# A change to a kernel

A Trainium2 kernel in raw Bass for eight cores. Each change is traced through the code before it is run; then its result is given, and at the end why.

## The inputs

From the reference program:

~~~python
D_MODEL = 1024
BATCH = 32
SEQ = 2048
DEPTH = 1
MIX_WIDTH = D_MODEL
POOL_WIDTH = MIX_WIDTH // 2
POOL_WINDOWS = (2, 4, 8, 16)
POOL_GROUPS = len(POOL_WINDOWS)
POOL_CH = POOL_WIDTH // POOL_GROUPS
SGU_WIDTH = MIX_WIDTH - POOL_WIDTH
SGU_HEADS = 4
SGU_HD = SGU_WIDTH // SGU_HEADS
CHUNK = 128
IN_COLS = POOL_WIDTH + 2 * SGU_WIDTH
D_FF = int(math.ceil((8 * D_MODEL / 3) / 256) * 256)
LN_EPS = 1e-5
DEEPNORM_ALPHA = float((2.0 * DEPTH) ** 0.25)
DEEPNORM_BETA = float((8.0 * DEPTH) ** -0.25)
kernel_name = "hybrid_pool_sgu_deepnorm_layer"
def setup_inputs(seed: int = 0) -> dict:
    key = jax.random.key(seed)
    ks = jax.random.split(key, 16)
    f32 = jnp.float32
    def nrm(k, shape, scale):
        return jax.random.normal(k, shape, f32) * scale
    return {
        "x": jax.random.normal(ks[0], (BATCH, SEQ, D_MODEL), f32),
        "w_in": nrm(ks[1], (DEPTH, D_MODEL, IN_COLS), D_MODEL ** -0.5),
        "pool_w": nrm(ks[2], (DEPTH, POOL_GROUPS, POOL_CH, POOL_CH), POOL_CH ** -0.5),
        "pool_scale": 1.0 + nrm(ks[3], (DEPTH, POOL_WIDTH), 0.1),
        "sgu_ln_g": 1.0 + nrm(ks[4], (DEPTH, SGU_WIDTH), 0.01),
        "sgu_ln_b": nrm(ks[5], (DEPTH, SGU_WIDTH), 0.01),
        "sgu_w": nrm(ks[6], (DEPTH, SGU_HEADS, CHUNK, CHUNK), CHUNK ** -0.5),
        "sgu_b": 1.0 + nrm(ks[7], (DEPTH, SGU_HEADS, CHUNK), 0.01),
        "w_out": nrm(ks[8], (DEPTH, MIX_WIDTH, D_MODEL), MIX_WIDTH ** -0.5 * DEEPNORM_BETA),
        "ln1_g": 1.0 + nrm(ks[9], (DEPTH, D_MODEL), 0.01),
        "ln1_b": nrm(ks[10], (DEPTH, D_MODEL), 0.01),
        "w_gate_up": nrm(ks[11], (DEPTH, D_MODEL, 2 * D_FF), D_MODEL ** -0.5),
        "w_down": nrm(ks[12], (DEPTH, D_FF, D_MODEL), D_FF ** -0.5 * DEEPNORM_BETA),
        "ln2_g": 1.0 + nrm(ks[13], (DEPTH, D_MODEL), 0.01),
        "ln2_b": nrm(ks[14], (DEPTH, D_MODEL), 0.01),
    }
~~~

## The kernel

This version passes the check below. Parts that the changes do not touch are left out, as marked.

~~~python
import numpy as np
from contextlib import ExitStack
import concourse.bass as bass
import concourse.mybir as mybir
from concourse.bass_utils import run_bass_kernel_spmd
F32 = mybir.dt.float32
F16 = mybir.dt.float16
AF = mybir.ActivationFunctionType
ALU = mybir.AluOpType
N_CORES = 8
D = 1024
SEQ = 2048
TOK = 4 * SEQ
T = 1024
NT = TOK // T
DFF = 2816
NJ = DFF // 128
NH = NJ // 2
ALPHA = float(2.0 ** 0.25)
# ... lines 20 to 25 left out
    def wait_ge(self, sem, value):
        if self.seen.get(sem.name, 0) < value:
            self.seen[sem.name] = value
            self.engine.wait_ge(sem, value)
SEMAPHORES = (
# ... lines 31 to 33 left out
    "dx1 dy1 dx2 dy2 do "
    "qset qhalo qpad qv1 qv2 qa1 qb1 qc1 qa2 qb2 qpr "
# ... lines 36 to 42 stand in the diff
GATE_UP_AT = {x: i + 1 for i, x in enumerate(GATE_UP)}
N_GU = len(GATE_UP)
GU_BLOCK = {1: 0, 2: 1, 6: 2, 5: 3, 7: 4, 4: 5, 3: 6}
GU_SIDE = {1: "B11", 2: "B21", 6: "T2", 5: "T1", 7: "T3", 4: "T4", 3: "B22"}
# ... lines 47 to 53 stand in the diff
KSPLIT = ((0, 2), (2, 4), (4, 6), (6, 8), (8, 10), (10, 11))
# ... lines 55 to 60 stand in the diff
    return PREP_BUF[:k].count(q)
def n_gu(t, name, j):
    return t * N_GU + GATE_UP_AT[(name, j)]
def n_dn(t, phase, i):
    return (phase * 8 + i + 1) if t == 0 else 96 + 28 * (t - 1) + phase * 4 + i + 1
def n_plain(chunk):
    return 16 * ((1 if chunk % 6 == 5 else 2) + (2 if chunk >= 7 else 0))
def n_dd(t, i):
# ... lines 69 to 74 stand in the diff
    at, had = {}, [0] * 7
    def put(key, slot):
# ... lines 77 to 82 stand in the diff
                put(("dn", t, i), (4 + i) % 7)
        if t + 1 < NT:
# ... lines 85 to 90 left out
CHUNK = chunk_table()
def build_nc():
    nc = bass.Bass("TRN2", target_bir_lowering=False)
    def din(name, shape):
        return nc.dram_tensor(name, list(shape), F32, kind="ExternalInput").ap()
    x_d = din("x", [TOK, D])
# ... lines 97 to 117 left out
    out_d = nc.dram_tensor("out", [TOK, D], F32, kind="ExternalOutput").ap()
# ... lines 119 to 122 left out
    with ExitStack() as es:
        def sb(name, shape, dt):
            return es.enter_context(nc.sbuf_tensor("sb_" + name, list(shape), dt))
        aR = sb("a", [128, 2 * NJ * 512], F16)
        hT = sb("hT", [128, 7 * 2048], F16)
        H = sb("h", [128, 12, D], F32)
        M = sb("mix", [128, 8, T], F16)
        XS = sb("xs", [128, 8192], F16)
# ... lines 131 to 137 left out
        ident = sb("ident", [128, 128], F16)
# ... lines 139 to 148 left out
        junk = sb("junk", [128, D], F16)
        ps = es.enter_context(nc.psum_tensor("ps", [128, 8, 512], F32))
        S = {n: es.enter_context(nc.semaphore("s_" + n)) for n in SEMAPHORES}
        def several(name, n):
            return [es.enter_context(nc.semaphore(f"s_{name}{i}")) for i in range(n)]
# ... lines 154 to 157 left out
        t_row, t_store = several("row", 12), several("store", 12)
        t_x = several("x", 2)
        t_prep, t_preps = several("prep", 3), several("preps", 3)
        def fv(region, byte_lo, n):
            return region[:, byte_lo // 2: byte_lo // 2 + 2 * n].bitcast(F32)
        def hv(region, byte_lo, n):
            return region[:, byte_lo // 2: byte_lo // 2 + n]
# ... lines 165 to 181 left out
        uv = hv(aR, U_O, 4 * T).rearrange("p (h t) -> p h t", h=4)
        zv = hv(aR, Z_O, 8 * 512).rearrange("p (b c) -> p b c", b=8)
# ... lines 184 to 189 stand in the diff
            return hTv(n).rearrange("p (k t) -> p k t", k=4)
        woutp = H[:, 10:12, :].rearrange("p a c -> p (a c)").bitcast(F16)
# ... lines 192 to 195 left out
        def col(r, c):
            return st[:, r, c:c + 1]
        def cols(r0, n, c):
# ... lines 199 to 209 stand in the diff
            return hv(aR, A_HALF + j * 1024, 512)
# ... lines 211 to 217 left out
        def pe_program(e):
            w = Once(e)
            def group(bank, pairs, start=True, stop=True):
                n = len(pairs)
                for i, (lhsT, rhs) in enumerate(pairs):
                    ins = e.matmul(ps[:, bank, :], lhsT=lhsT, rhs=rhs, start=start and i == 0,
                                   stop=stop and i == n - 1, skip_group_check=True)
                return ins
# ... lines 226 to 271 left out
            def u_stage(t, c, banks, free):
                for half in range(2):
                    q = 2 * c + half
# ... lines 275 to 289 stand in the diff
                p_stage(t)
                if t == 0:
                    for c in range(2):
                        u_stage(0, c, (2 * c, 2 * c + 1), [("ap", 2 * c + 1 + h) for h in range(2)])
                    setup()
                    u_stage(0, 2, (4, 5), (("afold", 8), ("afold", 1)))
# ... lines 296 to 307 stand in the diff
                w.wait_ge(S["tsb"], 16)
                for h in range(4):
                    ins = e.matmul(ps[:, 4, h * 128:(h + 1) * 128], lhsT=sb16[:, h * 128:(h + 1) * 128],
# ... lines 311 to 325 left out
            def gate(t, k, bank):
                half, h = k // 4, k % 4
                w.wait_ge(S["dzv"], 8 * t + 4 * half + 4)
                for q in range(4):
                    ins = e.matmul(ps[:, bank, q * 128:(q + 1) * 128],
                                   lhsT=zv[:, half * 4 + q, h * 128:(h + 1) * 128], rhs=wsT[:, h, :],
                                   start=True, stop=True, skip_group_check=True)
                ins.then_inc(S["pg"], 1)
# ... lines 334 to 342 stand in the diff
                        w.wait_ge(S["twouts"], 16)
                    else:
                        wv = []
                        for kh in range(2):
# ... lines 347 to 353 stand in the diff
                    elif t == 1:
                        w.wait_ge(S["ddn"], n_dd(0, 8 + (4, 5, 6, 7, 3, 0, 1, 2)[i]))
                    elif i < 4:
# ... lines 357 to 363 stand in the diff
                blk, side = GU_BLOCK[name], GU_SIDE[name]
# ... lines 365 to 373 left out
                elif side == "B21":
                    w.wait_ge(S["at"], 16 * t + 8)
                elif side == "B22":
                    w.wait_ge(S["at"], 16 * t + 16)
# ... lines 378 to 392 stand in the diff
                    w.wait_ge(S["as2"], NJ * t + j + 1)
                elif name == 3:
                    w.wait_ge(S["as4"], NJ * t + j + 1)
                elif name == 7:
# ... lines 397 to 403 stand in the diff
                wv = gblk(j, blk).rearrange("p (k f) -> p k f", k=4)
# ... lines 405 to 407 left out
            def gate_up(t):
                k = 0
                for n, (name, j) in enumerate(GATE_UP):
                    product(t, name, j)
                    c = j if name in (1, 2, 6) else j + 1
                    if n >= len(GATE_HEAD) and name in (2, 3) and t + 1 < NT and k < 8:
# ... lines 414 to 423 stand in the diff
                        down(t, n - (N_GU - 4))
                    elif c == NJ:
                        plain_down(n - (N_GU - 4))
            def plain_down(n):
                chunk, b = n // 8, n % 8
                dh, k0 = chunk // 6, (chunk % 6) * 2
# ... lines 430 to 452 left out
            def down(t, n):
# ... lines 454 to 467 left out
                elif phase == 1:
# ... lines 469 to 471 left out
                    w.wait_ge(S["da1"], NJ * (t + 1))
                elif phase == 2:
                    src = hv(aR, A11, NH * 512)
                    w.wait_ge(S["das"], 24 * base + 18)
# ... lines 476 to 482 stand in the diff
                elif phase == 5:
                    src = hv(aR, A22, NH * 512)
                    w.wait_ge(S["dm2"], NJ * (t + 1))
# ... lines 486 to 498 left out
            for k in range(8):
                w.wait_ge(S["afold" if k < 4 else "au"], k + 4 if k < 4 else k + 1)
                gate(0, k, k)
            out_stage(0)
# ... lines 503 to 517 stand in the diff
                w.wait_ge(S["pv"], 8 * t + b + 1)
# ... lines 519 to 521 left out
            def copy_p(t, q):
                g, half = q // 2, q % 2
                w.wait_ge(S["pp"], 8 * t + q + 1)
                e.activation(out=xp[:, g, 16 + half * 512:16 + half * 512 + 512], in_=ps[:, q, :],
                             func=AF.Copy).then_inc(S["ap"], 1)
            def gelu_u(t, q, bank):
                c, half = q // 2, q % 2
# ... lines 529 to 585 stand in the diff
                silu1(t, 0)
# ... lines 587 to 596 left out
                for c in range(3, NJ + 1):
# ... lines 598 to 600 left out
                    if c < NJ:
# ... lines 602 to 607 stand in the diff
                    gelu_v(t, b)
# ... lines 609 to 612 left out
                if t == 0:
                    for q in range(4):
                        gelu_u(0, q, q)
                    for i in range(8):
                        w.wait_ge(S["pset"], i + 2)
                        e.activation(out=fold[:, i * 512:(i + 1) * 512], in_=ps[:, (5 + i) % 8, :],
                                     func=AF.Copy).then_inc(S["afold"], 1)
                    for q in range(4, 8):
# ... lines 621 to 640 stand in the diff
            in_stage(0)
            out_stage(0)
# ... lines 643 to 648 stand in the diff
                    for i in range(4, 8):
# ... lines 650 to 664 stand in the diff
                return e.tensor_tensor(out=out, in0=in0, in1=in1, op=op)
# ... lines 666 to 705 left out
            def gate(t, k, bank):
# ... lines 707 to 715 left out
                w.wait_ge(S["au"], 8 * t + 2 * h + half + 1)
                tt(mixh(h, half), mixh(h, half), uv[:, h, half * 512:half * 512 + 512],
# ... lines 718 to 724 stand in the diff
                b = (4, 5, 6, 7, 0, 1, 2, 3)[i]
                if t == 0:
                    w.wait_ge(S["ddn"], 16)
                elif b >= 4:
                    w.wait_ge(S["ddn"], n_dd(t, 20 + b - 4))
                else:
                    w.wait_ge(S["ddn"], n_dd(t, 24 + b))
# ... lines 732 to 772 stand in the diff
# ... lines 773 to 781 left out
            def weight_sums(j):
# ... lines 783 to 788 left out
                tt(gblk(j, 2), gblk(j, 3), gblk(j, 0), ALU.subtract).then_inc(S["dsum"], 1)
                w.wait_ge(S["dsum"], n + 3)
                tt(gblk(j, 6), gblk(j, 1), gblk(j, 2), ALU.subtract).then_inc(S["dsum"], 1)
# ... lines 792 to 806 stand in the diff
                if j == 0 and t + 1 < NT:
# ... lines 808 to 822 stand in the diff
# ... lines 823 to 849 left out
# ... lines 850 to 856 stand in the diff
                    w.wait_ge(S["ddn"], n_dd(t, 4 * (phase - 1) + i if phase < 5 else 8 + i))
                ins = e.scalar_tensor_tensor(out=hh, in0=hh, scalar=ALPHA if first else 1.0, in1=ps[:, bank[i], :],
                                             op0=ALU.mult, op1=ALU.add,
                                             **({"accum_out": st[:, 16 + b, dh:dh + 1]} if last else {}))
                ins.then_inc(S["ddn"], 1)
# ... lines 862 to 889 left out
            def down(t):
# ... lines 891 to 912 left out
                for i in range(1, 4):
                    down_row(t, 1, i)
# ... lines 915 to 925 stand in the diff
                        if phase == 5:
                            mean2(t, i)
# ... lines 928 to 933 stand in the diff
                        mean2(t - 1, i)
                for i in range(16):
                    out_row(t, i)
                    if t and i < 4:
                        shift2(t - 1, i)
                    elif t and i in (5, 7, 9, 11):
                        gain2(t - 1, 4 + (i - 5) // 2)
                    if i >= 12:
                        mean1(t, i - 8)
                    elif 4 <= i < 8:
                        mean1(t, i - 4)
            def in_stage(t):
                for b in range(8):
                    v_stats(t, b)
                    if b % 2 == 1 and b > 1:
                        v_normal(t, b - 3)
                        v_normal(t, b - 2)
                    if t >= 2 and b in (5, 7):
                        shift2(t - 2, 4 + (b - 5) // 2)
                v_normal(t, 6)
                v_normal(t, 7)
                for i in range(6, 8):
                    if t >= 2:
                        shift2(t - 2, i)
                for g in range(4):
                    pool_scan(t, g)
                    pool_mix(t, g)
                    if t == 0 and g == 0:
                        setup_early()
                    if t == 0 and g == 1:
                        setup_bias()
# ... lines 965 to 969 left out
            for t in range(NT):
                gate_up(t)
                down(t)
                if t + 1 == NT:
# ... lines 974 to 977 left out
                    for i in range(4, 8):
# ... lines 979 to 990 stand in the diff
            def v_rstd(t, p):
# ... lines 992 to 998 left out
                e.tensor_tensor(out=c(9), in0=c(8), in1=nhalf[:, 0:2].rearrange("p (n o) -> p n o", o=1),
# ... lines 1000 to 1006 stand in the diff
                e.tensor_tensor(out=cols(r, 4, 5), in0=cols(r, 4, 4),
                                in1=nhalf[:, 0:4].rearrange("p (n o) -> p n o", o=1), op=ALU.pow).then_inc(S["qb1"], 1)
                w.wait_ge(S["qb1"], n)
                e.tensor_tensor(out=cols(r, 4, 6), in0=cols(r, 4, 2), in1=cols(r, 4, 5),
                                op=ALU.mult).then_inc(S["qc1"], 1)
# ... lines 1012 to 1018 stand in the diff
# ... lines 1019 to 1029 left out
            def in_stage(t):
                for p in range(4):
                    v_rstd(t, p)
                for g in range(4):
                    pads(t, g)
# ... lines 1035 to 1121 left out
            for t in range(NT):
                if t:
# ... lines 1124 to 1137 stand in the diff
                    for k in range(3):
# ... lines 1139 to 1145 left out
        def sp_program(e):
            w = Once(e)
            def load_rows(t, b):
# ... lines 1149 to 1154 stand in the diff
                    w.wait_ge(S["po"], 16)
                    w.wait_ge(S["tsout"], 16 * 4)
                else:
                    w.wait_ge(t_store[s], 16 * (t // 2))
                    if t == 2:
# ... lines 1160 to 1175 stand in the diff
                        if t + 1 < NT and CHUNK[("in", t + 1, i)][0] in COVER[s]:
# ... lines 1177 to 1187 left out
            def store_prep(k):
                q = PREP_BUF[k]
# ... lines 1190 to 1199 stand in the diff
                k0, k1 = KPARTS[c]
# ... lines 1201 to 1205 left out
            def load_out(t, n):
# ... lines 1207 to 1212 stand in the diff
                e.dma_start(out=rw(s), in_=scr_out[n]).then_inc(t_chunk[s], 16)
# ... lines 1214 to 1245 left out
            for t in range(NT):
                for j in range(NJ):
                    if t:
                        load_gate_up(t, j)
                    if t == 0:
# ... lines 1251 to 1257 stand in the diff
                            if PREP_AT[k] == j:
                                store_prep(k)
                if t == 1:
# ... lines 1261 to 1264 left out
                    for n in range(2, 4):
# ... lines 1266 to 1271 stand in the diff
                if t + 1 == NT:
# ... lines 1273 to 1328 left out
    wv = wi[:, :, 1024:1536].reshape(2, 4, 128, 512).transpose(0, 2, 1, 3).reshape(2, 128, 2048)
# ... lines 1330 to 1364 left out
~~~

## The check

Each version is built for the chip and then run in the instruction-level simulator with its race detector on. The run must end, and the outputs must be finite and agree with the reference within bounds. A version can fail by a data race, a semaphore race, a deadlock, NaN or inf, wrong values, a read of memory that it has not written, or a refusal by the build. The simulator fills memory that was never written with NaN and refuses most reads of bytes that still belong to an earlier tile.

## Change 1, to the kernel above

~~~diff
--- before.py
+++ after.py
@@ -36,7 +36,7 @@
     "tident tsmall tsb twoutp twouts tnorm "
     "tx00 tx01 tx1 tw0 tw1 tw2 tw3 tw4 tw5 tsin tsout"
 ).split()
-GATE_HEAD = ((1, 0), (2, 0), (1, 1), (2, 1), (6, 0), (6, 1), (5, 0), (7, 0), (1, 2), (3, 0), (4, 0), (2, 2),
+GATE_HEAD = ((1, 0), (2, 0), (1, 1), (2, 1), (1, 2), (6, 0), (6, 1), (5, 0), (7, 0), (3, 0), (4, 0), (2, 2),
              (5, 1), (7, 1), (6, 2), (3, 1), (4, 1))
 GATE_STEP = ((1, 0), (5, 1), (2, 0), (7, 1), (6, 0), (3, 1), (4, 1))
 GATE_UP = GATE_HEAD + tuple((p, c - d) for c in range(3, NJ + 1) for p, d in GATE_STEP if c - d < NJ)
@@ -47,7 +47,7 @@
 GU_SUM = {5: 1, 7: 2, 6: 3, 3: 4}
 HB = {"B11": 0, "B21": 1, "B22": 2, "T1": 3, "T2": 4, "T3": 5, "T4": 6}
 XB = (5, 6, 7, 4)
-TR_BANKS = (6, 7, 0, 4, 1, 3, 2, 5)
+TR_BANKS = ((0, 1, 2, 3), (5, 6, 3, 7))
 YB = (0, 1, 2, 3)
 PLAIN_BANKS = (5, 6, 7, 4, 0, 1, 2, 3)
 KPARTS = ((0, 4), (4, 8), (8, 11))
@@ -55,6 +55,9 @@
 COVER = {0: (0, 1), 1: (1, 2, 3), 2: (3, 4, 5), 3: (5, 6)}
 ENDS_ON = {0: 20, 1: 21, 2: 21, 3: 21, 4: 18, 5: 19, 6: 19}
 IN_ORDER = (0, 1, 4, 5, 2, 3)
+LAST = tuple(("dn", NT - 2, i) for i in range(9)) + tuple(("out", NT - 1, i) for i in range(4)) + tuple(
+    ("dn", NT - 2, i) for i in range(9, 21))
+LAST_SLOT = (4, 5, 6, 0, 1, 2, 3, 4, 5, 6, 0, 1, 2, 3, 0, 4, 5, 6, 1, 2, 3, 0, 4, 5, 6)
 PREP_BUF = (0, 1, 2, 0, 1, 2, 0, 1, 0, 1, 0)
 PREP_AT = (3, 5, 7, 9, 11, 13, 15, 17, 19)
 def n_prep(q, k):
@@ -69,6 +72,14 @@
     return i + 1 if t == 0 else 16 + 28 * (t - 1) + i + 1
 def n_q2(t, i):
     return 2 * t + i // 4 + 1 if t + 1 < NT or i < 4 else 2 * t + i - 2
+def n_sq1(t, b):
+    return 16 * t + b + 1 - (8 if t == NT - 1 else 0)
+def n_sq2(t, i):
+    return 16 * t + 9 + i + (8 if t == NT - 2 else 0)
+def out_at(t, i):
+    return (i // 8, i % 8) if t == NT - 1 else ((i // 4) % 2, i // 8 * 4 + i % 4)
+def out_bank(t, i):
+    return i % 4 if t == NT - 1 else i % 8
 def row_slot(t, b):
     return b if b >= 4 or t % 2 == 0 else 8 + b
 def chunk_table():
@@ -77,6 +88,10 @@
         had[slot] += 1
         at[key] = (slot, had[slot])
     for t in range(NT):
+        if t == NT - 2:
+            for key, slot in zip(LAST, LAST_SLOT):
+                put(key, slot)
+            continue
         n = 21 if t else 12
         if t:
             for i in range(21):
@@ -184,6 +199,11 @@
         z16 = [hv(aR, i * 2048, D) for i in range(4)] + [hv(hT, 24576, D), hv(hT, 26624, D),
                                                          hv(aR, A_HALF, D), hv(aR, A_HALF + 2048, D)]
         gv = [fv(hT, 12288 + i * 2048, 512) for i in range(4)]
+        M2 = M[:].rearrange("p a t -> p (a t)")
+        def zrow(t, b):
+            return hv(M2, b * 2048, D) if t == NT - 1 else z16[b]
+        def hrow(t, b):
+            return fv(XS, (b - 4) * 4096, D) if t == NT - 1 and b >= 4 else H[:, row_slot(t, b), :]
         def hTv(n, k0=0, k1=4):
             return hT[:, HB[n] * 2048 + k0 * 512: HB[n] * 2048 + k1 * 512]
         def h_side(n):
@@ -199,11 +219,12 @@
             return st[:, r0:r0 + n, c:c + 1]
         def row1(t, b):
             return (t % 2) * 8 + b
-        s1 = [fv(XS, q * 2048, 512) for q in range(2)]
-        s2 = [fv(XS, 4096 + q * 2048, 512) for q in range(2)]
-        s4 = [fv(XS, 8192 + q * 2048, 512) for q in range(2)]
-        l1 = [hv(XS, 12288 + q * 1024, 512) for q in range(2)]
-        l2 = [hv(XS, 14336 + q * 1024, 512) for q in range(2)]
+        def tmp(t):
+            r = M2 if t == NT - 1 else XS
+            return ([fv(r, q * 2048, 512) for q in range(2)], [fv(r, 4096 + q * 2048, 512) for q in range(2)],
+                    [fv(r, 8192 + q * 2048, 512) for q in range(2)], [hv(r, 12288 + q * 1024, 512) for q in range(2)],
+                    [hv(r, 14336 + q * 1024, 512) for q in range(2)])
+        TMP = [tmp(t) for t in range(NT)]
         def a1v(j):
             return hv(aR, j * 1024, 512)
         def a2v(j):
@@ -275,15 +296,15 @@
                     in_weights(t, 4 + c // 2)
                     w.wait_ge(S[free[half][0]], free[half][1])
                     channel_group(t, 4 + c // 2, c % 2, half, banks[half]).then_inc(S["pu"], 1)
-            def transposes(t, half, banks, free):
+            def transposes(t, half, free):
                 w.wait_ge(S["tident"], 16)
                 w.wait_ge(S["az"], 8 * t + 4 * half + 4)
                 for i, k in enumerate((0, 4, 1, 5, 2, 6, 3, 7)):
-                    w.wait_ge(S[free[i][0]], free[i][1])
-                    pv = ps[:, banks[i], :].bitcast(F16)
+                    w.wait_ge(S[free[i // 2][0]], free[i // 2][1])
+                    pv = ps[:, TR_BANKS[half][i // 2], :].bitcast(F16)[:, (i % 2) * 512:(i % 2) * 512 + 512]
                     for q in range(4):
-                        ins = e.transpose(pv[:, q * 128:(q + 1) * 128], z16[half * 4 + q][:, k * 128:(k + 1) * 128],
-                                          ident[:])
+                        ins = e.transpose(pv[:, q * 128:(q + 1) * 128],
+                                          zrow(t, half * 4 + q)[:, k * 128:(k + 1) * 128], ident[:])
                     ins.then_inc(S["pt"], 1)
             def in_stage(t):
                 v_stage(t)
@@ -296,12 +317,12 @@
                     u_stage(0, 3, (6, 7), (("afold", 2), ("afold", 3)))
                     return
                 p = t - 1
-                transposes(p, 0, range(8), [("ap", 8 * t + i + 1) for i in range(8)])
-                for c in range(3):
-                    u_stage(t, c, (2 * c, 2 * c + 1), [("at", 16 * p + 2 * c + 1 + h) for h in range(2)])
-                transposes(p, 1, TR_BANKS, [("at", 16 * p + 7), ("at", 16 * p + 8)]
-                           + [("au", 8 * t + i + 1) for i in TR_BANKS[2:]])
-                u_stage(t, 3, (6, 7), [("at", 16 * p + 9 + h) for h in range(2)])
+                transposes(p, 0, [("ap", 8 * t + i + 1) for i in range(4)])
+                u_stage(t, 0, (4, 5), [("ap", 8 * t + 5 + h) for h in range(2)])
+                u_stage(t, 1, (6, 7), [("ap", 8 * t + 7 + h) for h in range(2)])
+                u_stage(t, 2, (0, 1), [("at", 16 * p + 2 + 2 * h) for h in range(2)])
+                transposes(p, 1, [("au", 8 * t + 2), ("au", 8 * t + 3), ("at", 16 * p + 8), ("au", 8 * t + 4)])
+                u_stage(t, 3, (2, 4), [("at", 16 * p + 6), ("au", 8 * t + 1)])
             def setup():
                 w.wait_ge(S["ap"], 5)
                 w.wait_ge(S["dws"], 1)
@@ -334,9 +355,8 @@
             def out_stage(t):
                 w.wait_ge(S["dM"], 4 * t + 4)
                 for i in range(16):
-                    grp, dh, r = i // 8, (i // 4) % 2, i % 4
-                    b = grp * 4 + r
-                    w.wait_ge(S["dg2"], 8 * t + 4 * grp + 4)
+                    dh, b = out_at(t, i)
+                    w.wait_ge(S["dg2"], 8 * t + 4 * (b // 4) + 4)
                     if t == 0:
                         wv = [fold[:, dh * 2048:(dh + 1) * 2048], wouts[:, dh * 2048:(dh + 1) * 2048]]
                         w.wait_ge(S["afold"], 4 * dh + 4)
@@ -347,7 +367,11 @@
                             s, n = CHUNK[("out", t, dh * 2 + kh)]
                             w.wait_ge(t_chunk[s], 16 * n)
                             wv.append(rw(s))
-                    if i >= 8:
+                    if t == NT - 1 and i >= 4:
+                        w.wait_ge(S["do"], 16 * t + i - 3)
+                    elif t == NT - 1:
+                        w.wait_ge(S["ddn"], n_dd(t - 1, 4 + i))
+                    elif i >= 8:
                         w.wait_ge(S["do"], 16 * t + i - 7)
                     elif t == 0:
                         w.wait_ge(S["dg1"], i + 1)
@@ -357,7 +381,7 @@
                         w.wait_ge(S["ddn"], n_dd(t - 1, 20 + i))
                     else:
                         w.wait_ge(S["ddn"], n_dd(t - 1, 24 + (3, 0, 1, 2)[i - 4]))
-                    group(i % 8, [(M[:, k, b * 128:(b + 1) * 128], wv[k // 4][:, (k % 4) * 512:(k % 4) * 512 + 512])
+                    group(out_bank(t, i), [(M[:, k, b * 128:(b + 1) * 128], wv[k // 4][:, (k % 4) * 512:(k % 4) * 512 + 512])
                                   for k in range(8)]).then_inc(S["po"], 1)
             def product(t, name, j):
                 s, q = j % 4, 0 if name in (1, 2, 6) else 1
@@ -378,15 +402,19 @@
                 else:
                     w.wait_ge(S["dT"], 8 * t + {"T1": 3, "T2": 4, "T3": 7, "T4": 8}[side])
                 if name == 1:
-                    if j < 3:
-                        w.wait_ge(S["at"], 16 * t + 9 + TR_BANKS.index(j))
+                    if j < 3 and t + 1 == NT:
+                        w.wait_ge(S["at"], 16 * t + 2 * j + 2)
+                    elif j < 3:
+                        w.wait_ge(S["au"], 8 * (t + 1) + 5 + j)
                     else:
                         w.wait_ge(S["al2"], NJ * t + j - 2)
                 elif name == 2:
                     if j:
                         w.wait_ge(S["ds1"], NJ * t + j)
+                    elif t + 1 == NT:
+                        w.wait_ge(S["ddn"], n_dd(t - 1, 27))
                     else:
-                        w.wait_ge(S["at"], 16 * t + 9 + TR_BANKS.index(4))
+                        w.wait_ge(S["au"], 8 * (t + 2))
                 elif name == 6:
                     w.wait_ge(S["as1"], NJ * t + j + 1)
                 elif name == 5:
@@ -397,7 +425,7 @@
                     if j:
                         w.wait_ge(S["da1"], NJ * t + j)
                     else:
-                        w.wait_ge(S["at"], 16 * t + 9 + TR_BANKS.index(3))
+                        w.wait_ge(S["at"], 16 * t + 16)
                 else:
                     w.wait_ge(S["da2"], NJ * t + j + 1)
                 bank = 4 if name == 2 else 3 if name in (7, 4) else j % 3
@@ -414,10 +442,8 @@
                         bank = 5 + (7 - k) % 3
                         if k >= 3:
                             w.wait_ge(S["dg1"], 8 * (t + 1) + k - 2)
-                        elif bank == 5:
+                        else:
                             w.wait_ge(S["at"], 16 * t + 16)
-                        else:
-                            w.wait_ge(S["au"], 8 * (t + 2))
                         gate(t + 1, k, bank)
                         k += 1
                     if c == NJ and t:
@@ -476,7 +502,10 @@
                     w.wait_ge(S["ddn"], n_dd(t, i))
                 elif phase == 3:
                     src = hv(aR, A21, NH * 512)
-                    w.wait_ge(S["ddn"], n_dd(t, 4 + i))
+                    if t + 2 == NT:
+                        w.wait_ge(S["do"], 16 * (t + 1) + 13 + i)
+                    else:
+                        w.wait_ge(S["ddn"], n_dd(t, 4 + i))
                 elif phase == 4:
                     src = hv(hT, E1, NH * 512)
                     w.wait_ge(S["ddn"], n_dd(t, 8 + i))
@@ -503,15 +532,24 @@
             in_stage(1)
             for t in range(NT):
                 gate_up(t)
+                if t == NT - 2:
+                    for n in range(4, 20):
+                        down(t, n)
+                    out_stage(t + 1)
+                    for n in range(20, 34):
+                        down(t, n)
+                    transposes(t + 1, 0, [("ddn", n_dd(t, 20 + i)) for i in range(4)])
+                    down(t, 34)
+                    transposes(t + 1, 1, [("ddn", n_dd(t, 24)), ("ddn", n_dd(t, 25)), ("at", 16 * (t + 1) + 8),
+                                          ("ddn", n_dd(t, 26))])
+                    down(t, 35)
+                    continue
                 for n in range(4, 96 if t == 0 else 36):
                     (down if t else plain_down)(*((t, n) if t else (n,)))
                 if t + 1 < NT:
                     out_stage(t + 1)
                 if t + 2 < NT:
                     in_stage(t + 2)
-                elif t + 2 == NT:
-                    transposes(t + 1, 0, range(8), [("do", 16 * (t + 1) + 9 + i) for i in range(8)])
-                    transposes(t + 1, 1, TR_BANKS, [("at", 16 * (t + 1) + i + 1) for i in TR_BANKS])
         def act_program(e):
             w = Once(e)
             def gelu_v(t, b):
@@ -529,57 +567,60 @@
                 w.wait_ge(S["pu"], 8 * t + q + 1)
                 e.activation(out=uv[:, c, half * 512:half * 512 + 512], in_=ps[:, bank, :],
                              func=AF.Gelu).then_inc(S["au"], 1)
-            def evict_transposes(t, half, i, bank):
+            def evict_transposes(t, half, i):
                 k = (0, 4, 1, 5, 2, 6, 3, 7)[i]
                 n = ("B11", "T3")[half] if k < 4 else ("B21", "B22")[half]
+                pv = ps[:, TR_BANKS[half][i // 2], :].bitcast(F16)[:, (i % 2) * 512:(i % 2) * 512 + 512]
                 w.wait_ge(S["tsmall"], 16 * 9)
-                w.wait_ge(S["pt"], 16 * t + 8 * half + i + 1)
-                e.activation(out=hTv(n, k % 4, k % 4 + 1), in_=ps[:, bank, :].bitcast(F16)[:, 0:512], func=AF.Identity,
+                w.wait_ge(S["pt"], 16 * t + 8 * half + i // 2 * 2 + 2)
+                e.activation(out=hTv(n, k % 4, k % 4 + 1), in_=pv, func=AF.Identity,
                              scale=g1T[:, k:k + 1], bias=b1T[:, k:k + 1]).then_inc(S["at"], 1)
-            def square(slot, row, n):
+            def square(hb, row, n):
                 if n > 1:
                     w.wait_ge(S["aq"], n - 1)
-                e.activation(out=junk[:], in_=H[:, slot, :], func=AF.Square, bias=col(row, 2),
+                e.activation(out=junk[:], in_=hb, func=AF.Square, bias=col(row, 2),
                              accum_out=col(row, 3)).then_inc(S["aq"], 1)
             def square1(t, b):
                 w.wait_ge(S["dnm1"], 8 * t + b + 1)
-                square(row_slot(t, b), row1(t, b), 16 * t + b + 1)
+                square(hrow(t, b), row1(t, b), n_sq1(t, b))
             def square2(t, i):
                 b = (4, 5, 6, 7, 0, 1, 2, 3)[i]
                 w.wait_ge(S["dnm2"], 8 * t + i + 1)
-                square(row_slot(t, b), 16 + b, 16 * t + 8 + i + 1)
+                square(hrow(t, b), 16 + b, n_sq2(t, i))
             def normalise(t, b):
                 r = row1(t, b)
                 w.wait_ge(S["qc1"], 2 * t + b // 4 + 1)
                 if b == 4:
                     w.wait_ge(S["tsout"], 16 * 4)
-                e.activation(out=z16[b], in_=H[:, row_slot(t, b), :], func=AF.Identity, scale=col(r, 5),
+                if t == NT - 1:
+                    w.wait_ge(S["po"], 16 * NT)
+                e.activation(out=zrow(t, b), in_=hrow(t, b), func=AF.Identity, scale=col(r, 5),
                              bias=col(r, 6)).then_inc(S["az"], 1)
             def copy1(t, j):
                 w.wait_ge(S["pgu"], n_gu(t, 1, j))
                 if j == 0:
                     w.wait_ge(S["pu"], 8 * min(t + 2, NT))
-                e.activation(out=s1[j % 2], in_=ps[:, j % 3, :], func=AF.Copy).then_inc(S["as1"], 1)
+                e.activation(out=TMP[t][0][j % 2], in_=ps[:, j % 3, :], func=AF.Copy).then_inc(S["as1"], 1)
             def copy2(t, j):
                 w.wait_ge(S["pgu"], n_gu(t, 6, j))
                 if t or j > 1:
                     w.wait_ge(S["da1"], NJ * t + j - 1)
-                e.activation(out=s2[j % 2], in_=ps[:, j % 3, :], func=AF.Copy).then_inc(S["as2"], 1)
+                e.activation(out=TMP[t][1][j % 2], in_=ps[:, j % 3, :], func=AF.Copy).then_inc(S["as2"], 1)
             def copy4(t, j):
                 w.wait_ge(S["pgu"], n_gu(t, 5, j))
                 if t or j > 1:
                     w.wait_ge(S["da2"], NJ * t + j - 1)
-                e.activation(out=s4[j % 2], in_=ps[:, j % 3, :], func=AF.Copy).then_inc(S["as4"], 1)
+                e.activation(out=TMP[t][2][j % 2], in_=ps[:, j % 3, :], func=AF.Copy).then_inc(S["as4"], 1)
             def silu1(t, j):
                 w.wait_ge(S["ds1"], NJ * t + j + 1)
                 if t or j > 1:
                     w.wait_ge(S["dm1"], NJ * t + j - 1)
-                e.activation(out=l1[j % 2], in_=s1[j % 2], func=AF.Silu).then_inc(S["al1"], 1)
+                e.activation(out=TMP[t][3][j % 2], in_=TMP[t][0][j % 2], func=AF.Silu).then_inc(S["al1"], 1)
             def silu2(t, j):
                 w.wait_ge(S["pgu"], n_gu(t, 3, j))
                 if t or j > 1:
                     w.wait_ge(S["dm2"], NJ * t + j - 1)
-                e.activation(out=l2[j % 2], in_=ps[:, j % 3, :], func=AF.Silu).then_inc(S["al2"], 1)
+                e.activation(out=TMP[t][4][j % 2], in_=ps[:, j % 3, :], func=AF.Silu).then_inc(S["al2"], 1)
             def gate_up(t):
                 copy1(t, 0)
                 copy1(t, 1)
@@ -602,6 +643,8 @@
                         silu1(t, c)
                         copy2(t, c)
                     silu2(t, c - 1)
+                    if t == NT - 1 and c < 7:
+                        square2(t - 1, c + 1)
             def in_stage(t):
                 p = t - 1
                 for b in range(8):
@@ -621,20 +664,20 @@
                         gelu_u(0, q, q)
                     return
                 for i in range(8):
-                    evict_transposes(p, 0, i, i)
+                    evict_transposes(p, 0, i)
                 for q in range(6):
-                    gelu_u(t, q, q)
+                    gelu_u(t, q, (4, 5, 6, 7, 0, 1)[q])
                 for i in range(8):
                     if i in (4, 6):
-                        gelu_u(t, 4 + i // 2, 4 + i // 2)
-                    evict_transposes(p, 1, i, TR_BANKS[i])
+                        gelu_u(t, 4 + i // 2, 2 if i == 4 else 4)
+                    evict_transposes(p, 1, i)
             def out_stage(t):
                 if t:
                     for i in range(4, 8):
                         square2(t - 1, i)
                 for b in range(4):
                     square1(t, b)
-                for b in range(4 if t + 1 == NT else 3):
+                for b in range(3):
                     normalise(t, b)
                 for b in range(4, 8):
                     square1(t, b)
@@ -643,6 +686,17 @@
             in_stage(1)
             for t in range(NT):
                 gate_up(t)
+                if t == NT - 2:
+                    for b in range(8):
+                        square1(t + 1, b)
+                    for b in range(8):
+                        normalise(t + 1, b)
+                    for i in range(4):
+                        square2(t, i)
+                    for half in range(2):
+                        for i in range(8):
+                            evict_transposes(t + 1, half, i)
+                    continue
                 for i in range(4):
                     square2(t, i)
                 if t + 1 == NT:
@@ -650,15 +704,7 @@
                         square2(t, i)
                     break
                 out_stage(t + 1)
-                if t + 2 < NT:
-                    in_stage(t + 2)
-                else:
-                    for b in range(4, 8):
-                        normalise(t + 1, b)
-                    for i in range(8):
-                        evict_transposes(t + 1, 0, i, i)
-                    for i in range(8):
-                        evict_transposes(t + 1, 1, i, TR_BANKS[i])
+                in_stage(t + 2)
         def dve_program(e):
             w = Once(e)
             def tt(out, in0, in1, op):
@@ -718,7 +764,7 @@
                    ALU.mult).then_inc(S["dg2"], 1)
             def mean1(t, b):
                 r = row1(t, b)
-                w.wait_ge(S["do"], 16 * t + 8 * (b // 4) + b % 4 + 5)
+                w.wait_ge(S["do"], 16 * t + (8 + b if t == NT - 1 else 8 * (b // 4) + b % 4 + 4) + 1)
                 e.tensor_scalar(out=col(r, 2), in0=col(r, 0), scalar1=col(r, 1), scalar2=-1.0 / D, op0=ALU.add,
                                 op1=ALU.mult).then_inc(S["dnm1"], 1)
             def mean2(t, i):
@@ -732,41 +778,40 @@
                 e.tensor_scalar(out=col(16 + b, 2), in0=col(16 + b, 0), scalar1=col(16 + b, 1), scalar2=-1.0 / D,
                                 op0=ALU.add, op1=ALU.mult).then_inc(S["dnm2"], 1)
             def gain1(t, b):
-                hb, r = H[:, row_slot(t, b), :], row1(t, b)
+                hb, r = hrow(t, b), row1(t, b)
                 w.wait_ge(S["tnorm"], 16 * 4)
                 w.wait_ge(S["az"], 8 * t + b + 1)
                 e.scalar_tensor_tensor(out=hb, in0=hb, scalar=col(r, 2), in1=g1B[:], op0=ALU.add,
                                        op1=ALU.mult).then_inc(S["dx1"], 1)
             def shift1(t, b):
-                hb, r = H[:, row_slot(t, b), :], row1(t, b)
+                hb, r = hrow(t, b), row1(t, b)
                 w.wait_ge(S["tnorm"], 16 * 4)
                 w.wait_ge(S["dx1"], 8 * t + b + 1)
                 e.scalar_tensor_tensor(out=hb, in0=hb, scalar=col(r, 5), in1=b1B[:], op0=ALU.mult,
                                        op1=ALU.add).then_inc(S["dy1"], 1)
             def gain2(t, i):
                 b = (4, 5, 6, 7, 0, 1, 2, 3)[i]
-                hb = H[:, row_slot(t, b), :]
+                hb = hrow(t, b)
                 w.wait_ge(S["tnorm"], 16 * 4)
-                w.wait_ge(S["aq"], 16 * t + 8 + i + 1)
+                w.wait_ge(S["aq"], n_sq2(t, i))
                 e.scalar_tensor_tensor(out=hb, in0=hb, scalar=col(16 + b, 2), in1=g2B[:], op0=ALU.add,
                                        op1=ALU.mult).then_inc(S["dx2"], 1)
             def shift2(t, i):
                 b = (4, 5, 6, 7, 0, 1, 2, 3)[i]
-                hb = H[:, row_slot(t, b), :]
+                hb = hrow(t, b)
                 w.wait_ge(S["tnorm"], 16 * 4)
                 w.wait_ge(S["qb2"], n_q2(t, i))
                 w.wait_ge(S["dx2"], 8 * t + i + 1)
                 e.scalar_tensor_tensor(out=hb, in0=hb, scalar=col(16 + b, 5), in1=b2B[:], op0=ALU.mult,
                                        op1=ALU.add).then_inc(S["dy2"], 1)
             def out_row(t, i):
-                grp, dh, r = i // 8, (i // 4) % 2, i % 4
-                b = grp * 4 + r
+                dh, b = out_at(t, i)
                 s = row_slot(t, b)
-                hh = H[:, s, dh * 512:(dh + 1) * 512]
+                hh = hrow(t, b)[:, dh * 512:(dh + 1) * 512]
                 w.wait_ge(t_row[s], 16 * (t + 1 if b >= 4 else t // 2 + 1))
                 w.wait_ge(S["po"], 16 * t + i + 1)
                 rr = row1(t, b)
-                e.scalar_tensor_tensor(out=hh, in0=hh, scalar=ALPHA, in1=ps[:, i % 8, :], op0=ALU.mult, op1=ALU.add,
+                e.scalar_tensor_tensor(out=hh, in0=hh, scalar=ALPHA, in1=ps[:, out_bank(t, i), :], op0=ALU.mult, op1=ALU.add,
                                        accum_out=st[:, rr, dh:dh + 1]).then_inc(S["do"], 1)
             def operand_sums(t, lo, hi):
                 for n in range(lo, hi):
@@ -792,15 +837,15 @@
             def add1(t, j):
                 w.wait_ge(S["as1"], NJ * t + j + 1)
                 w.wait_ge(S["pgu"], n_gu(t, 2, j))
-                tt(s1[j % 2], ps[:, 4, :], s1[j % 2], ALU.add).then_inc(S["ds1"], 1)
+                tt(TMP[t][0][j % 2], ps[:, 4, :], TMP[t][0][j % 2], ALU.add).then_inc(S["ds1"], 1)
             def add2(t, j):
                 w.wait_ge(S["as4"], NJ * t + j + 1)
                 w.wait_ge(S["pgu"], n_gu(t, 7, j))
-                tt(a2v(j), ps[:, 3, :], s4[j % 2], ALU.add).then_inc(S["da2"], 1)
+                tt(a2v(j), ps[:, 3, :], TMP[t][2][j % 2], ALU.add).then_inc(S["da2"], 1)
             def times2(t, j):
                 w.wait_ge(S["da2"], NJ * t + j + 1)
                 w.wait_ge(S["al2"], NJ * t + j + 1)
-                tt(a2v(j), a2v(j), l2[j % 2], ALU.mult).then_inc(S["dm2"], 1)
+                tt(a2v(j), a2v(j), TMP[t][4][j % 2], ALU.mult).then_inc(S["dm2"], 1)
             def add_and_times1(t, j):
                 w.wait_ge(S["as2"], NJ * t + j + 1)
                 w.wait_ge(S["pgu"], n_gu(t, 4, j))
@@ -808,15 +853,20 @@
                     w.wait_ge(S["qhalo"], 4 * ((t + 1) // 2 + 1))
                 if t == 1 and j == 15:
                     w.wait_ge(t_preps[2], 16 * n_prep(2, NH))
-                tt(a1v(j), ps[:, 3, :], s2[j % 2], ALU.add).then_inc(S["da1"], 1)
+                tt(a1v(j), ps[:, 3, :], TMP[t][1][j % 2], ALU.add).then_inc(S["da1"], 1)
                 w.wait_ge(S["da1"], NJ * t + j + 1)
                 w.wait_ge(S["al1"], NJ * t + j + 1)
-                tt(a1v(j), a1v(j), l1[j % 2], ALU.mult).then_inc(S["dm1"], 1)
+                tt(a1v(j), a1v(j), TMP[t][3][j % 2], ALU.mult).then_inc(S["dm1"], 1)
             def aside(t, c, part):
                 if t == 0 and part == 0 and 3 <= c < NJ - 1:
                     weight_sums(c + 1)
                 if t + 1 < NT and 3 <= c < 7:
                     gate(t + 1, 2 * (c - 3) + part, 5 + (7 - 2 * (c - 3) - part) % 3)
+                elif t + 1 == NT and part == 0 and 3 <= c < 15:
+                    if c < 7:
+                        shift2(t - 1, c - 3)
+                    else:
+                        (gain2 if c < 11 else shift2)(t - 1, 4 + (c - 7) % 4)
                 elif part and t and 7 <= c < 23:
                     (gain1 if (c - 7) % 2 == 0 else shift1)(t, (c - 7) // 2)
             def gate_up(t):
@@ -850,7 +900,7 @@
             def down_row(t, phase, i):
                 b, dh, first, last, bank = ((i, 0, 1, 0, XB), (i, 0, 0, 1, YB), (4 + i, 0, 1, 0, XB), (4 + i, 1, 1, 0, YB),
                                             (4 + i, 1, 0, 1, XB), (4 + i, 0, 0, 1, YB), (i, 1, 1, 1, XB))[phase]
-                hh = H[:, row_slot(t, b), dh * 512:(dh + 1) * 512]
+                hh = hrow(t, b)[:, dh * 512:(dh + 1) * 512]
                 w.wait_ge(S["dy1"], 8 * t + b + 1)
                 w.wait_ge(S["pdn"], n_dn(t, phase, i))
                 if not first:
@@ -915,11 +965,21 @@
                 for i in range(4):
                     act_sum(t, 3, i)
                     down_row(t, 2, i)
-                for i in range(2):
-                    act_sum(t, 3, 4 + i)
-                    down_row(t, 3, i)
-                for i in range(2, 4):
-                    down_row(t, 3, i)
+                if t == NT - 2:
+                    for n in range(4, 6):
+                        act_sum(t, 3, n)
+                    for i in range(16):
+                        out_row(t + 1, i)
+                        if i >= 8:
+                            mean1(t + 1, i - 8)
+                    for i in range(4):
+                        down_row(t, 3, i)
+                else:
+                    for i in range(2):
+                        act_sum(t, 3, 4 + i)
+                        down_row(t, 3, i)
+                    for i in range(2, 4):
+                        down_row(t, 3, i)
                 for phase in range(4, 6):
                     for i in range(4):
                         down_row(t, phase, i)
@@ -928,6 +988,9 @@
                 for i in range(4):
                     gain2(t, i)
                     down_row(t, 6, i)
+                if t == NT - 2:
+                    for i in range(4, 8):
+                        mean2(t, i)
             def out_stage(t):
                 if t:
                     for i in range(4, 8):
@@ -979,12 +1042,9 @@
                         gain2(t, i)
                         shift2(t, i)
                     break
-                out_stage(t + 1)
                 if t + 2 < NT:
+                    out_stage(t + 1)
                     in_stage(t + 2)
-                else:
-                    for i in range(4, 8):
-                        shift2(t, i)
         def pool_program(e):
             w = Once(e)
             e.memset(nhalf[:], -0.5).then_inc(S["qset"], 1)
@@ -1000,7 +1060,7 @@
                                 op=ALU.pow).then_inc(S["qv2"], 1)
             def norm1(t, grp):
                 r, n = row1(t, 4 * grp), 2 * t + grp + 1
-                w.wait_ge(S["aq"], 16 * t + 4 * grp + 4)
+                w.wait_ge(S["aq"], n_sq1(t, 4 * grp + 3))
                 e.tensor_scalar(out=cols(r, 4, 4), in0=cols(r, 4, 3), scalar1=1.0 / D, scalar2=EPS, op0=ALU.mult,
                                 op1=ALU.add).then_inc(S["qa1"], 1)
                 w.wait_ge(S["qa1"], n)
@@ -1012,7 +1072,7 @@
             def norm2(t, i, n):
                 r = 16 + (4, 5, 6, 7, 0, 1, 2, 3)[i]
                 done = n_q2(t, i + n - 1)
-                w.wait_ge(S["aq"], 16 * t + 8 + i + n)
+                w.wait_ge(S["aq"], n_sq2(t, i + n - 1))
                 e.tensor_scalar(out=cols(r, n, 4), in0=cols(r, n, 3), scalar1=1.0 / D, scalar2=EPS, op0=ALU.mult,
                                 op1=ALU.add).then_inc(S["qa2"], 1)
                 w.wait_ge(S["qa2"], done)
@@ -1124,14 +1184,18 @@
                     if t + 2 < NT:
                         load_x(t + 2, 0)
                         load_x(t + 2, 1)
+                if t == NT - 2:
+                    norm1(t + 1, 0)
+                    norm1(t + 1, 1)
                 norm2(t, 0, 4)
                 if t + 1 == NT:
                     for i in range(4, 8):
                         norm2(t, i, 1)
                     break
                 norm2(t, 4, 4)
-                norm1(t + 1, 0)
-                norm1(t + 1, 1)
+                if t + 2 < NT:
+                    norm1(t + 1, 0)
+                    norm1(t + 1, 1)
                 if t + 2 < NT:
                     in_stage(t + 2)
                 if t == 0:
@@ -1149,6 +1213,9 @@
                 s = row_slot(t, b)
                 if t == 0:
                     w.wait_ge(S["pp"], b + 1)
+                elif t == NT - 1 and b >= 4:
+                    w.wait_ge(S["dm1"], NJ * t)
+                    w.wait_ge(S["dm2"], NJ * t)
                 elif b >= 4:
                     w.wait_ge(t_store[s], 16 * t)
                 elif t == 1:
@@ -1160,16 +1227,18 @@
                         w.wait_ge(t_preps[0], 16 * n_prep(0, NH))
                         w.wait_ge(t_preps[1], 16 * n_prep(1, NH))
                 r0 = t * T + b * 128
-                e.dma_start(out=H[:, s, :], in_=x_d[r0:r0 + 128, :]).then_inc(t_row[s], 16)
+                e.dma_start(out=hrow(t, b), in_=x_d[r0:r0 + 128, :]).then_inc(t_row[s], 16)
             def store_rows(t, i):
                 b = (4, 5, 6, 7, 0, 1, 2, 3)[i]
                 s, r0 = row_slot(t, b), t * T + b * 128
                 w.wait_ge(S["dy2"], 8 * t + i + 1)
-                e.dma_start(out=out_d[r0:r0 + 128, :], in_=H[:, s, :]).then_inc(t_store[s], 16)
+                e.dma_start(out=out_d[r0:r0 + 128, :], in_=hrow(t, b)).then_inc(t_store[s], 16)
             def load_gate_up(t, j):
                 s = j % 4
                 if j >= 4:
                     w.wait_ge(S["pgu"], n_gu(t, 4, j - 4))
+                elif t + 1 == NT:
+                    w.wait_ge(S["pdn"], n_dn(t - 1, 5 if s < 2 else 6, 3))
                 else:
                     w.wait_ge(S["po"], 16 * (t + 1))
                     for i in range(6):
@@ -1190,10 +1259,19 @@
                 w.wait_ge(S["qpr"], 4 * k + 4)
                 e.dma_start(out=scr_dn[:, :, k * 512:(k + 1) * 512].rearrange("i p c -> p i c"),
                             in_=prep_v(q, 0, 7).rearrange("p (i c) -> p i c", i=7)).then_inc(t_preps[q], 16)
+            def released(key):
+                at = LAST.index(key)
+                name, t, n = [k for k, s in zip(LAST[:at], LAST_SLOT) if s == LAST_SLOT[at]][-1]
+                if name == "dn":
+                    w.wait_ge(S["pdn"], n_dn(t, n // 3, 3))
+                else:
+                    w.wait_ge(S["po"], 16 * t + 8 * (n // 2) + 8)
             def load_down(t, n):
-                s = (4 + n) % 7
+                s = CHUNK[("dn", t, n)][0]
                 phase, c = n // 3, n % 3
-                if n < 7:
+                if t == NT - 2 and n >= 7:
+                    released(("dn", t, n))
+                elif n < 7:
                     w.wait_ge(S["pgu"], n_gu(t, 4, ENDS_ON[s]))
                 else:
                     w.wait_ge(S["pdn"], n_dn(t, (n - 7) // 3, 3))
@@ -1207,6 +1285,8 @@
                 s = CHUNK[("out", t, n)][0]
                 if t == 1:
                     w.wait_ge(S["pdn"], 8 * (5 + n) + 8)
+                elif t == NT - 1:
+                    released(("out", t, n))
                 else:
                     w.wait_ge(S["pdn"], n_dn(t - 1, (14 + n) // 3, 3))
                 w.wait_ge(S["tsout"], 16 * 4)
@@ -1251,7 +1331,9 @@
                         store_gate_up(j)
                     if j in (8, 9, 10, 11) and t + 1 < NT and t != 1:
                         load_rows(t + 1, j - 8)
-                    if t and j < 4:
+                    if t + 1 == NT and (7 <= j < 11 or 14 <= j < 18):
+                        store_rows(t - 1, j - 7 if j < 11 else j - 10)
+                    elif t and t + 1 < NT and j < 4:
                         store_rows(t - 1, 4 + j)
                     if t == 1:
                         for k in range(9):
@@ -1266,6 +1348,12 @@
                         load_down(1, n)
                     for b in range(4):
                         load_rows(2, b)
+                if t == NT - 2:
+                    for b in range(4, 8):
+                        load_rows(t + 1, b)
+                    for name, u, n in LAST:
+                        (load_down if name == "dn" else load_out)(u, n)
+                    continue
                 if t:
                     for n in range(4 if t == 1 else 0, 21):
                         load_down(t, n)
~~~

### Trace

1. Hunks in order.
 - GATE_HEAD moves (1, 2) ahead of (6, 0).
 - TR_BANKS becomes four banks per half.
 - LAST and LAST_SLOT give the weight ring (7 slots) a new order for t = NT-2 = 6 (NT = 8); chunk_table uses them.
 - n_sq1, n_sq2, out_at, out_bank renumber `aq` for t = 6 and 7, and `do` and the out banks for t = 7.
 - zrow and hrow put z of tile 7 in M and its rows 4..7 in XS; TMP moves the temporaries of t = 7 to M.
 - PE: transposes, in_stage, out_stage, product and gate waits change; for t = 6, out_stage(7) goes between downs 19 and 20, and transposes go around down 34.
 - ACT, DVE and Pool are reordered for t = 6 and 7.
 - SP: load_rows(7, b >= 4) waits `dm1`, `dm2`; `released`, load_out, store_rows(6) change; a new t = 6 block ends in `continue`.

2. GATE_HEAD. Name 1 uses bank j % 3, so (1, 2) writes bank 2 and (6, 0) writes bank 0. (6, 0) still waits `as1`, and (1, 2) waits `au >= 8 * (t + 1) + 7`. That is gelu q = 6, which reads bank 2 under the new u_stage(t, 3, (2, 4)). Closed.

3. Two transposes in one bank: `(i % 2) * 512` f16 gives 2 × 1024 B = 2048 B, one bank. Could ACT read the bank while PE writes its second half? evict_transposes waits `16 * t + 8 * half + i // 2 * 2 + 2`, so both are done. They accumulate nothing, and the Trainium skill's PSUM page says a 2-byte transpose overwrites; 512 elements at an even start keep pairs aligned.

4. in_stage bank hand-over. Half 0 takes banks 0..3 after `ap` 8t+1..4. u q = 0..3 takes 4..7 after `ap` 8t+5..8. q = 4, 5 take 0, 1 after `at` 16p+2 and 16p+4. Half 1 takes 5, 6, 3, 7 after `au` 8t+2, `au` 8t+3, `at` 16p+8, `au` 8t+4. q = 6, 7 take 2, 4 after `at` 16p+6 and `au` 8t+1. The gelu banks (4, 5, 6, 7, 0, 1), 2, 4 agree. For gate banks 5..7, `at >= 16 * t + 16` covers half 1.

5. The `aq` count. Tile 5 square2 ends at 96, and square1(6) takes 97..104. n_sq1(7, b) = 105..112; n_sq2(6, 0..3) = 113..116; square2(6, 4..7) in gate_up(7) takes 117..120; n_sq2(7, 0) = 121. This matches ACT's order.

6. Out banks at t = 7. Rows i < 4 take bank i after `n_dd(6, 4 + i)`, which is phase 1 in YB. Later rows wait `do` 112 + i - 3, the row four back. Phase 3 waits `do` 112 + 13 + i, the last out_row in bank i. mean1(7, b) waits 112 + 8 + b + 1, where out_at puts row b, dh 1. Closed.

7. M and XS. zrow ends at 7 * 2048 + 2048 = 16384 B, the size of M. normalise(7) waits `po >= 128`, so the out matmuls have read M. copy1(7) follows ACT's evicts, which waited for all transposes. XS rows 4 × 4096 = 16384 B fit. XS still holds tile 6's temporaries, hence the `dm1`, `dm2` waits in load_rows. Whether phase 6 of down reads hT, which evicts now write before downs 34 and 35 finish, lies in left-out lines; no fault is charged.

8. The ring. LAST_SLOT has 9 + 4 + 12 = 25 entries. dn7 slot 4 after dn0; out0 slot 6 after dn2; dn9 slot 3 after dn6; dn10 slot 0 after out1 (`po` 120); dn20 slot 6 after dn13. Gate slots 0 and 1 cover ring slots 0..3, last used by dn17, dn14, dn15, dn16, so phase 5 suffices; slots 2 and 3 wait for phase 6. No reuse is early.

9. SP's order at t = 6. After its j loop it issues
 `for b in range(4, 8): load_rows(t + 1, b)` and only then `for name, u, n in LAST: ...`.
 load_rows(7, 4) takes the branch `elif t == NT - 1 and b >= 4` and waits `S["dm1"] >= NJ * t` = 22 * 7 = 154 and `S["dm2"] >= 154`. Each tile adds 22 to each, so 154 includes j = 21 of tile 6. Can that be reached before dn0 of tile 6 is loaded?

10. PE at the end of gate_up(6). For c = 22 the GATE_STEP entries with c - d < 22 are (5, 21), (7, 21), (3, 21), (4, 21), the last four products. Each has c == NJ, so `if c == NJ and t:` runs `down(t, n - (N_GU - 4))`, that is down(6, 0) straight after product (5, 21) and before (7, 21), (3, 21) and (4, 21).

11. What down(6, 0) needs: phase 0 weights, chunk dn0 in slot 4. Its own wait line is left out, but the weights of tile 6 come only from load_down, and for t = 6 the printed calls are those in the LAST loop: the ordinary `for n in range(4 if t == 1 else 0, 21)` loop is skipped by `continue`, and CHUNK gives dn0 one place. So down(6, 0) must wait for a load that SP has not issued.

12. What SP needs: dm2 = 154 needs times2(6, 21), which waits `da2` (product (7, 21)) and `al2` from silu2, which waits `pgu >= n_gu(6, 3, 21)`. dm1 = 154 needs `pgu` of (4, 21). All three products stand behind down(6, 0) on PE, whose matmuls start in program order. Could Once drop the wait? Only if SP already waited for 154 on those semaphores, and no earlier tile can ask that much. Cycle: SP waits dm2, dm2 waits PE's (3, 21), PE waits chunk dn0, dn0 waits SP.

13. The old order had no such cycle: load_down(6, 0) waited only `pgu` of (4, 18), which precedes down(6, 0), and tile 7's rows 4..7 waited for `t_store` instead.

14. Remaining: the Pool order norm1(7) then norm2(6, 0, 4) matches ACT's; stores of tile 6 follow shift2 at c 3..6 and 11..14. These hold but come after the stall.

15. Forecast: steps 9 to 12 give a circular wait at the end of tile 6's gate_up, on every schedule, before any new t = 7 access executes. The run should stop in a deadlock; the only unseen piece is the exact wait line in down, and the data it must wait for has a single printed source.

Verdict before the run: it deadlocks (chance of passing: 4 in 100).

### Result

The version deadlocked.

~~~text
DeadlockException: Deadlock detected!
simulate(): machine quiescent with 5 timeline(s) still parked — deadlock:
  Core 0: DVE waits for PE, PE waits for SP, SP waits for DVE.
  Core 0: DVE is stuck at I-9858 (EventSemaphore, just before kernel.py:711): s_pgu (Sem105) is 1075 and must be >= 1076. PE I-22929 (Matmult, kernel.py:244) would add 1, but comes 11 instructions after I-22918, where PE is stuck; 156 more instructions would add to it.
  Core 0: PE is stuck at I-22918 (EventSemaphore, just before kernel.py:244): s_chunk4 (Sem181) is 432 and must be >= 448. SP I-1104 (DMACopy, kernel.py:1282) would add 16, but comes 7 instructions after I-1097, where SP is stuck; 6 more instructions would add to it.
  Core 0: SP is stuck at I-1097 (EventSemaphore, just before kernel.py:1230): s_dm1 (Sem137) is 153 and must be >= 154. DVE I-9870 (TensorTensor, kernel.py:711) would add 1, but comes 12 instructions after I-9858, where DVE is stuck; 22 more instructions would add to it.
  Core 0: PL is stuck at I-11323 (EventSemaphore, just before kernel.py:1064): s_aq (Sem118) is 104 and must be >= 108. ACT I-4433 (Activation, kernel.py:581) would add 1, but comes 5 instructions after I-4428, where ACT is stuck; 23 more instructions would add to it.
  Core 0: ACT is stuck at I-4428 (EventSemaphore, just before kernel.py:623): s_pgu (Sem105) is 1075 and must be >= 1077. PE I-22929 (Matmult, kernel.py:244) would add 1, but comes 11 instructions after I-22918, where PE is stuck; 156 more instructions would add to it.
~~~

## Trying a fix

Steps 9 to 12 found this: SP holds at s_dm1 153 of 154, PE at s_chunk4 432 of 448 (dn0), DVE at s_pgu 1075 of 1076. Issuing the row loads after dn0 to dn8, before out0, breaks it; rows are first needed in out_row.

~~~diff
--- before.py
+++ after.py
@@ -1350,7 +1350,8 @@
                         load_rows(2, b)
                 if t == NT - 2:
-                    for b in range(4, 8):
-                        load_rows(t + 1, b)
                     for name, u, n in LAST:
+                        if name == "out" and n == 0:
+                            for b in range(4, 8):
+                                load_rows(t + 1, b)
                         (load_down if name == "dn" else load_out)(u, n)
                     continue
~~~

Loads dn0 to dn8 wait only for pgu and phase 0 pdn, none of which needs tile 7's rows. dm1 and dm2 then reach 154, the rows go out, and out0 follows before out_stage(7). Every count and slot stays. The remaining risk is a fault hidden behind the stall: the new hT writes around downs 34 and 35, or XS and M reuse, where left-out lines decide. Chance of passing: 80 in 100.

The patched version passed the check.

The run confirms that moving the four row loads behind dn8 breaks the cycle, and that the stall hid no fault the check can see; the patched version was not run on a chip. The patch cures the fault and keeps the rest of the change. It gives up issuing the rows before chunks dn7 and dn8, which wait for phase 0 of down. That no other wait holds dn0 to dn8 rests partly on left-out lines of `load_down`.

## Why change 1 failed

SP issues its program in order, so a semaphore wait holds every load behind it. No wait may stand ahead of a load that the awaited event itself needs. `sp_program`, read beside the printed order of `pe_program`, broke that rule. Before the change, tile 7's rows 4 to 7 waited on `t_store` for the stores of tile 6's rows, which come later still than `gate_up(6)`. The place of those loads in `sp_program` is in left-out lines, but they cannot have stood ahead of dn0, since those stores need tile 6's `down` and that version passed.

A chip would hang too: the waits are real semaphore waits in program order, and the Trainium skill's hang page lists an unsatisfiable set of waits as a cause. That is not run.

The trace in hindsight. The forecast was right, and by the real cause. Steps 9 to 12 decided it, and they hold. The message shows SP parked on `s_dm1`, the first of its two waits, where step 12 closes the cycle over `dm2`. DVE is parked at product (7, 21), which step 12 also names, ahead of (3, 21) and (4, 21), which the last counts of `dm2` and `dm1` need.

Step 11 rested on the left-out wait inside `down`; the message settles it as `s_chunk4`. Step 7 left open whether evicts overwrite hT still read by downs; the pass of the patched version, which keeps those lines, shows no such fault in the simulator.

To carry over. When a change moves loads to the front of an in-order queue and gives them a wait on the end of a phase, check whether another engine needs a later load of that queue before that phase can end.
